# A change to a kernel

A Trainium2 kernel in Tile for eight cores. Each change is traced through the code before it is run; then its result is given, and at the end why.

## The inputs

From the reference program:

~~~python
D_MODEL = 1024
BATCH = 1
SEQ = 2048
DEPTH = 1
DEC_BATCH = 1
DEC_SEQ = 256
PAST_LEN = 128
DA_HEADS = 4
DA_HEAD_DIM = 64
DA_V_DIM = 2 * DA_HEAD_DIM
DA_WIDTH = DA_HEADS * DA_V_DIM
RW_WIDTH = D_MODEL - DA_WIDTH
RW_HEAD = 64
RW_HEADS = RW_WIDTH // RW_HEAD
DECAY_LORA = 64
ICLR_LORA = 64
GATE_LORA = 128
D_FF = 4 * D_MODEL
ROPE_THETA = 10000.0
Q_BLOCK = 128
NORM_EPS = 1e-6
LN_X_EPS = 64e-5
DA_QK_COLS = DA_HEADS * 2 * DA_HEAD_DIM
DA_COLS = 2 * DA_QK_COLS + DA_WIDTH
RW_COLS = 3 * RW_WIDTH + DECAY_LORA + ICLR_LORA + GATE_LORA
IN_COLS = DA_COLS + RW_COLS
kernel_name = "hymba_diffattn_birwkv7_encoder"
_first_inputs = setup_float32
_narrow_inputs = setup_float32
~~~

The reference program's inputs, by name, type and shape, before any split over the cores:

~~~text
x_prompt: bfloat16 [1, 2048, 1024]
x_sample: bfloat16 [1, 256, 1024]
norm1_g: bfloat16 [1, 1024]
w_in: bfloat16 [1, 1024, 3328]
q_norm_g: bfloat16 [1, 64]
k_norm_g: bfloat16 [1, 64]
lam_q1: bfloat16 [1, 64]
lam_k1: bfloat16 [1, 64]
lam_q2: bfloat16 [1, 64]
lam_k2: bfloat16 [1, 64]
subln_g: bfloat16 [1, 128]
mu_prev: bfloat16 [1, 1792]
mu_next: bfloat16 [1, 1792]
w0: bfloat16 [1, 2, 512]
w_up: bfloat16 [1, 2, 64, 512]
a0: bfloat16 [1, 2, 512]
a_up: bfloat16 [1, 2, 64, 512]
g_up: bfloat16 [1, 128, 512]
k_k: bfloat16 [1, 512]
k_a: bfloat16 [1, 512]
r_k: bfloat16 [1, 8, 64]
ln_x_g: bfloat16 [1, 512]
ln_x_b: bfloat16 [1, 512]
w_out: bfloat16 [1, 1024, 1024]
norm2_g: bfloat16 [1, 1024]
w_ff1: bfloat16 [1, 1024, 4096]
w_ff2: bfloat16 [1, 4096, 1024]
~~~

## The kernel

This version passes the check below. Parts that the changes do not touch are left out, as marked.

~~~python
import math
from contextlib import ExitStack
import numpy as np
import concourse.bass as bass
from concourse import mybir
from concourse.kernels.custom_comms.mesh import (
    tile_mesh_allgather_device,
    tile_mesh_alltoall_device,
)
F32 = mybir.dt.float32
BF = mybir.dt.bfloat16
FH = mybir.dt.float16
AF = mybir.ActivationFunctionType
OP = mybir.AluOpType
AX = mybir.AxisListType
GROUPS = [list(range(8))]
SHARD = ("core_a", "core_b", "hbm")
CDEC = math.exp(-0.5)
T = 2304
SEGS = [(0, 512), (512, 512), (1024, 512), (1536, 512), (2048, 256)]
def input_shard_spec():
    return {}
def _consts():
    inv = 1.0 / (10000.0 ** (np.arange(0, 64, 2, dtype=np.float32) / 64))
    ang = np.arange(2048, dtype=np.float32)[:, None] * inv[None, :]
    ang = np.concatenate([ang, ang], -1)
    cos = np.cos(ang).T
# ... lines 28 to 40 left out
    i64 = np.concatenate([np.eye(64), np.eye(64)], 0)
    s = np.arange(64)[:, None]
    t = np.arange(64)[None, :]
    mk = np.zeros((2, 128, 320), np.float32)
    for d in range(2):
        lt = (s < t) if d == 0 else (s > t)
        le = (s <= t) if d == 0 else (s >= t)
        row = np.concatenate([le, le, -1.0 * lt, -1.0 * lt.T, -1.0 * lt], 1).astype(np.float32)
# ... lines 49 to 54 left out
    hm[0, 0] = hm[0, 2] = hm[7, 4] = hm[7, 5] = 0
    return cs, cbf, cfh, hm
def kernel(tc, ins, outs, dbg=None):
    nc = tc.nc
# ... lines 59 to 61 left out
    def dump(name, ap):
        if dbg is not None:
            dbg(nc, name, ap)
    cs_np, cbf_np, cfh_np, hm_np = _consts()
    cs_d = nc.inline_tensor(cs_np, "c_rope")
    cbf_d = nc.inline_tensor(cbf_np, "c_bf")
    cfh_d = nc.inline_tensor(cfh_np, "c_fh")
    hm_d = nc.inline_tensor(hm_np, "c_hm")
    V = nc.vector
    A = nc.scalar
    G = nc.gpsimd
    PE = nc.tensor
    SY = nc.sync
    PEE = mybir.EngineType.PE
    E2 = (slice(0, 64), slice(64, 128))
    base = es.enter_context(tc.tile_pool(name="base", bufs=1))
    psum = es.enter_context(tc.tile_pool(name="psum", bufs=1, space=bass.MemoryType.PSUM))
    def ps(tag, dt=F32, n=512):
        nb = {"s": 2, "pv": 1, "e": 1, "ra": 2, "rb": 2}[tag]
        return psum.tile([128, n], dt, tag=tag, bufs=nb, name="ps_" + tag)
    early = tc.alloc_tile_pool(name="early", bufs=1, side="right")
    am = tc.alloc_tile_pool(name="am", bufs=1)
    mid = tc.alloc_tile_pool(name="mid", bufs=1)
    e0 = tc.alloc_tile_pool(name="e0", bufs=1)
    xp = e0.tile([128, 2, 1024], BF, name="xp")
    xs = e0.tile([38, 1024], BF, name="xs")
    x_pr = ins["x_prompt"][0]
    x_sm = ins["x_sample"][0]
    p128 = pid * 128
    p64 = pid * 64
    p32 = pid * 32
    SY.dma_start(out=xp[:, 0, :], in_=x_pr[bass.ds(p128, 128), :])
    g1b = e0.tile([128, 1024], BF, name="g1b")
# ... lines 95 to 97 left out
    cfh = base.tile([128, 256], FH, name="cfh")
# ... lines 99 to 112 left out
    colb = base.tile([128, 16], BF, name="colb")
    colb2 = base.tile([128, 4], BF, name="colb2")
    V.memset(colb[:, 0:5], 0.0)
    hmk = base.tile([128, 6], F32, name="hmk")
    with nc.allow_non_contiguous_dma("columns"):
        SY.dma_start(out=hmk[:], in_=hm_d[bass.ds(pid, 1), :].partition_broadcast(128))
        for j, nm in ((1, "mu_prev"), (2, "mu_next")):
            src = ins[nm][0]
            SY.dma_start(out=colb2[:, j - 1 : j + 2 : 2], in_=src[1536:1792].rearrange("(j c) -> c j", j=2))
    w = ins["w_in"][0]
    def wload(name, parts, pool=None):
        n = sum(p[1] for p in parts)
        t_ = (pool or early).tile([128, 8, n], BF, name=name)
        o = 0
        for off, c in parts:
            SY.dma_start(out=t_[:, :, o : o + c], in_=w[:, bass.ds(off, c)].rearrange("(k p) c -> p k c", p=128))
            o += c
        return t_
    w_l = wload("w_l", [(3072, 256)], e0)
    w_rk = wload("w_rk", [(pid * 64 + 1536, 64), (pid * 64 + 2048, 64)])
    w_vv = wload("w_vv", [(pid * 64 + 2560, 64)])
    w_qk = wload("w_qk", [(pid * 64, 64), (pid * 64 + 512, 64)])
    w_vd = wload("w_vd", [((pid // 2) * 128 + 1024, 128)])
    with nc.allow_non_contiguous_dma("columns"):
        for j, nm in ((1, "mu_prev"), (2, "mu_next")):
            src = ins[nm][0]
            for h in range(2):
                SY.dma_start(out=colb[E2[h], j : j + 1], in_=src[bass.ds(p64 + 512 * h, 64)].unsqueeze(1))
            SY.dma_start(out=colb[0:64, j + 2 : j + 3], in_=src[bass.ds(p64 + 1024, 64)].unsqueeze(1))
        for d in range(2):
# ... lines 143 to 149 left out
    colf = base.tile([128, 32], F32, name="colf")
# ... lines 151 to 161 left out
    wup = base.tile([128, 2, 64], BF, name="wup")
    SY.dma_start(out=wup[0:64, :, :], in_=ins["w_up"][0][:, :, bass.ds(p64, 64)].rearrange("d r c -> r d c"))
    SY.dma_start(out=wup[64:128, :, :], in_=ins["a_up"][0][:, :, bass.ds(p64, 64)].rearrange("d r c -> r d c"))
    cbf = base.tile([128, 128 + 128 + 64 + 640 + 512], BF, name="cbf")
# ... lines 166 to 171 left out
    rope = early.tile([128, 2, 2048], FH, name="rope")
    SY.dma_start(out=rope[:], in_=cs_d[:, :, :])
    gup = base.tile([128, 64], BF, name="gup")
    SY.dma_start(out=gup[:], in_=ins["g_up"][0][:, bass.ds(p64, 64)])
    lnb_ = base.tile([128, 2, 64], BF, name="lnb_")
    SY.dma_start(out=lnb_[:, 0, :], in_=ins["ln_x_g"][0][bass.ds(p64, 64)].partition_broadcast(128))
    SY.dma_start(out=lnb_[:, 1, :], in_=ins["ln_x_b"][0][bass.ds(p64, 64)].partition_broadcast(128))
    lamb = base.tile([128, 4, 64], BF, name="lamb")
    for j, nm in enumerate(("lam_q1", "lam_k1", "lam_q2", "lam_k2")):
        SY.dma_start(out=lamb[:, j, :], in_=ins[nm][0].partition_broadcast(128))
    def cf(j, r=slice(0, 128)):
        return colf[r, j : j + 1]
    A.preload_act_table_set("natural_log_exp_and_others")
    def rs_pow(out, in_, epsj, rows=slice(0, 128), tmp=None):
        tmp = out if tmp is None else tmp
        A.activation(out=tmp, in_=in_, func=AF.Ln, bias=cf(epsj, rows))
        A.activation(out=out, in_=tmp, func=AF.Exp, scale=-0.5)
    def sigm(out, in_):
        A.activation(out=in_, in_=in_, func=AF.Ln, bias=1.0)
        A.activation(out=out, in_=in_, func=AF.Exp, scale=-1.0)
    hTA = early.tile([128, 8, 8, 128], FH, name="hTA")
    hTB = early.tile([128, 8, 8, 128], FH, name="hTB")
    hTs = early.tile([128, 8, 256], FH, name="hTs")
    hmA = e0.tile([128, 8, 128], FH, name="hmA")
    hmB = e0.tile([128, 8, 128], FH, name="hmB")
    hmS = e0.tile([128, 8, 32], FH, name="hmS")
    hmC = e0.tile([128, 8, 6], FH, name="hmC")
    hb = e0.tile([128, 3, 1024], FH, name="hb")
    st = e0.tile([128, 8], F32, name="st")
    sqj = e0.tile([128, 1024], F32, name="sqj")
# ... lines 202 to 204 left out
        A.activation(out=sqj[:n, :], in_=src, func=AF.Square, scale=1.0 / 32, accum_out=st[:n, ti : ti + 1])
        rs_pow(st[:n, 3 + ti : 4 + ti], st[:n, ti : ti + 1], 21, slice(0, n))
        V.scalar_tensor_tensor(out=hb[:n, ti, :], in0=src, scalar=st[:n, 3 + ti : 4 + ti], in1=g1b[:n, :], op0=OP.mult, op1=OP.mult)
        for q in range(2):
            pt = ps(("ra", "rb")[q], FH, 4 * n)
# ... lines 210 to 226 left out
    def mucoef(a, b):
        V.tensor_copy(out=colf[:, 1 + 2 * a : 1 + 2 * b], in_=colb2[:] if a == 2 else colb[:, 1:5])
        V.tensor_tensor(out=colf[:, 16 + a : 16 + b], in0=colf[:, 1 + 2 * a : 1 + 2 * b : 2], in1=colf[:, 2 + 2 * a : 2 + 2 * b : 2], op=OP.add)
        V.tensor_scalar(out=colf[:, 16 + a : 16 + b], in0=colf[:, 16 + a : 16 + b], scalar1=-1.0, scalar2=1.0, op0=OP.mult, op1=OP.add)
    mucoef(2, 4)
    mucoef(0, 2)
    V.tensor_copy(out=colf[:, 0:1], in_=colb[:, 0:1])
    V.tensor_copy(out=colf[:, 9:14], in_=colb[:, 9:14])
    V.tensor_scalar(out=colf[0:64, 0:1], in0=colf[0:64, 0:1], scalar1=0.125, scalar2=None, op0=OP.mult)
    V.tensor_scalar(out=colf[:, 9:11], in0=colf[:, 9:11], scalar1=-1.0, scalar2=None, op0=OP.mult)
    V.tensor_scalar(out=colf[:, 20:21], in0=colf[:, 12:13], scalar1=-1.0, scalar2=1.0, op0=OP.mult, op1=OP.add)
    lg = mid.tile([128, 8, 2, 292], FH, name="lg")
    ml = e0.tile([128, 2, 292], FH, name="ml")
    zl = e0.tile([128, 2, 296], FH, name="zl")
    G.memset(zl[:], 0.0)
    for j in range(2):
        pt = ps("s")
        for hm_, c0, n in ((hmA, 0, 128), (hmB, 128, 128), (hmS, 256, 32), (hmC, 288, 6)):
            for k in range(8):
                PE.matmul(pt[:, c0 : c0 + n], w_l[:, k, j * 128 : j * 128 + 128], hm_[:, k, :], start=(k == 0), stop=(k == 7))
        A.copy(out=zl[:, j, 1:261].rearrange("p (t f) -> p t f", t=2)[:, :, 0:128], in_=pt[:, 0:256].rearrange("p (t f) -> p t f", t=2))
        A.copy(out=zl[:, j, 261:293], in_=pt[:, 256:288])
        V.tensor_tensor(out=zl[:, j, 0:261:130], in0=pt[:, 288:291], in1=hmk[:, 0:3], op=OP.mult)
        V.tensor_tensor(out=zl[:, j, 129:260:130], in0=pt[:, 291:293], in1=hmk[:, 3:5], op=OP.mult)
        V.tensor_tensor(out=zl[:, j, 293:294], in0=pt[:, 293:294], in1=hmk[:, 5:6], op=OP.mult)
        m_ = ml[:, j, :]
        jj = 2 + j
        V.tensor_scalar(out=m_, in0=zl[:, j, 1:293], scalar1=cf(16 + jj), scalar2=None, op0=OP.mult)
        V.scalar_tensor_tensor(out=m_, in0=zl[:, j, 0:292], scalar=cf(1 + 2 * jj), in1=m_, op0=OP.mult, op1=OP.add)
        V.scalar_tensor_tensor(out=m_, in0=zl[:, j, 2:294], scalar=cf(2 + 2 * jj), in1=m_, op0=OP.mult, op1=OP.add)
        le = e0.tile([128, 292], F32, tag="le", name="le")
# ... lines 258 to 266 left out
    dm = mid.tile([128, 6, 128], FH, name="dm")
    V.memset(dm[:], 0.0)
    for q in range(3):
        cc_ = (16, 1, 2)[q]
        for h in range(2):
            hc = slice(h * 64, h * 64 + 64)
            V.tensor_scalar(out=dm[0:64, q, hc], in0=idh[0:64, 0:64], scalar1=colf[0:64, cc_ : cc_ + 1], scalar2=None, op0=OP.mult)
            V.tensor_scalar(out=dm[64:128, 3 + q, hc], in0=idh[64:128, 64:128], scalar1=colf[64:128, cc_ : cc_ + 1], scalar2=None, op0=OP.mult)
    dv = mid.tile([64, 3, 64], FH, name="dv")
    for q in range(3):
        cc_ = (17, 3, 4)[q]
        V.tensor_scalar(out=dv[:, q, :], in0=idh[0:64, 0:64], scalar1=colf[0:64, cc_ : cc_ + 1], scalar2=None, op0=OP.mult)
    Z = {}
    for nm, rows in (("rk", 128), ("v", 64)):
        Z[nm] = mid.tile([rows, 2312], FH, name="z_" + nm)
        for c in (0, 2050, 2308):
            G.memset(Z[nm][:, c : c + 2], 0.0)
    gss = mid.tile([128, 256], FH, name="gss")
    vt = mid.tile([128, 18, 64], BF, name="vt")
    qaug = am.tile([128, T], FH, name="qaug")
    kaug = am.tile([128, T], FH, name="kaug")
    V.memset(qaug[64:128, :], 0.0)
    V.memset(kaug[64:128, :], 0.0)
    V.memset(kaug[64:65, :], 1.0)
    vda = am.tile([128, 18, 130], BF, name="vda")
    G.memset(vda[:, :, 128:129], 1.0)
    y0 = mid.tile([128, 18, 64], BF, name="y0")
    reff = mid.tile([128, T], BF, name="reff")
    pq_ = mid.tile([128, 36, 192], BF, name="pq_")
    V.memset(pq_[:, :, 0:128], 0.0)
    gS = mid.tile([128, 36], F32, name="gS")
    bon = mid.tile([128, 18], F32, name="bon")
    zst = mid.tile([128, 36, 64], BF, name="zst")
    zal = mid.tile([128, 36, 64], BF, name="zal")
    oa = [base.tile([128, 8, 128], BF, name="oa%d" % t) for t in range(2)]
    orw = base.tile([128, 8, 2, 64], BF, name="orw")
    osm = base.tile([32, 8, 192], BF, name="osm")
    osw = base.tile([128, 2, 64], BF, name="osw")
    e0.release()
    el = tc.alloc_tile_pool(name="el", bufs=1)
    tr = tc.alloc_tile_pool(name="tr", bufs=1)
    def as_seg(ap, i):
        return ap.rearrange("p (r f) -> p r f", r=4) if i < 4 else ap
    def seg_rhs(i, k):
        if i < 2:
            return hTA[:, 4 * i : 4 * i + 4, k, :]
        if i < 4:
            return hTB[:, 4 * i - 8 : 4 * i - 4, k, :]
        return hTs[:, k, :]
    def seg_l(i, rows):
        if i < 2:
            return lg[rows, 4 * i : 4 * i + 4, 0, 0:128]
        if i < 4:
            return lg[rows, 4 * i - 8 : 4 * i - 4, 0, 130:258]
        return lg[rows, :, 0, 260:292]
    def proj(wt, i, n, m, tag="s"):
        pt = ps(tag)
        for k in range(8):
            PE.matmul(as_seg(pt[:m, :n], i), wt[:, k, :], seg_rhs(i, k), start=(k == 0), stop=(k == 7))
        return pt
    def zoff(i):
        return 2 + SEGS[i][0] + (2 if i == 4 else 0)
    def inproj(i):
        s0, n = SEGS[i]
        for j, (nm, wt, m) in enumerate((("rk", w_rk, 128), ("v", w_vv, 64))):
            pt = proj(wt, i, n, m, ("ra", "rb")[j])
            A.copy(out=Z[nm][:, zoff(i) : zoff(i) + n], in_=pt[:m, :n])
    QB = 1
    def qkproj(i):
        s0, n = SEGS[i]
        pq = proj(w_qk, i, n, 128)
        sq = early.tile([128, 512], BF, tag="qsqk", name="qsqk", bufs=QB)
        A.activation(out=sq[:, :n], in_=pq[:, :n], func=AF.Square, scale=0.125)
        pss = ps("pv")
        PE.matmul(pss[:, :n], bd1, sq[:, :n], start=True, stop=True)
        lnv = early.tile([128, 512], F32, tag="qyr", name="qyr", bufs=QB)
        rs_pow(lnv[:, :n], pss[:, :n], 21)
        xn = early.tile([128, 512], FH, tag="qxn", name="qxn", bufs=QB)
        V.scalar_tensor_tensor(out=xn[:, :n], in0=pq[:, :n], scalar=cf(0), in1=lnv[:, :n], op0=OP.mult, op1=OP.mult)
        pr = ps("s")
        PE.matmul(pr[:, :n], perm, xn[:, :n], start=True, stop=True)
        r0 = s0 if i < 4 else 0
        t1 = early.tile([128, 512], FH, tag="qkk", name="qkk", bufs=QB)
        V.tensor_tensor(out=t1[:, :n], in0=pr[:, :n], in1=rope[:, 1, r0 : r0 + n], op=OP.mult)
        G.tensor_tensor(out=xn[:, :n], in0=xn[:, :n], in1=rope[:, 0, r0 : r0 + n], op=OP.mult)
        V.tensor_tensor(out=t1[:, :n], in0=t1[:, :n], in1=xn[:, :n], op=OP.add)
        SY.dma_start(out=qaug[0:64, s0 : s0 + n], in_=t1[0:64, :n])
        SY.dma_start(out=kaug[0:64, s0 : s0 + n], in_=t1[64:128, :n])
    def vproj(i):
        b0 = SEGS[i][0] // 128
        nb = SEGS[i][1] // 128
        pt = ps(("ra", "rb")[i % 2])
        for b in range(nb):
            for k in range(8):
                if i < 2:
                    lh = hTA[:, b0 + b, k, :]
                elif i < 4:
                    lh = hTB[:, b0 + b - 8, k, 0:128]
                else:
                    lh = hTs[:, k, b * 128 : b * 128 + 128]
                PE.matmul(pt[:, b * 128 : b * 128 + 128], lh, w_vd[:, k, :], start=(k == 0), stop=(k == 7))
        A.copy(out=vda[:, b0 : b0 + nb, 0:128], in_=pt[:, : nb * 128].rearrange("p (b c) -> p b c", c=128))
    def tt(nm, dt=FH, n=512, bufs=None):
        return el.tile([128, n], dt, tag=nm, name=nm, bufs=bufs)
    def elem(i):
# ... lines 372 to 374 left out
        N = slice(0, n)
        r2 = tt("r2", bufs=2)
        k2 = tt("k2", bufs=2)
        z = Z["rk"]
        o = zoff(i)
        pk = ps("s")
        pr_ = ps("s")
        for q in range(3):
            oo = o + (0, -1, 1)[q]
            PE.matmul(pk[:, N], dm[:, 3 + q, :], z[:, oo : oo + n], start=(q == 0), stop=(q == 2))
        A.copy(out=k2[:, N], in_=pk[:, N])
        for q in range(3):
            oo = o + (0, -1, 1)[q]
            PE.matmul(pr_[:, N], dm[:, q, :], z[:, oo : oo + n], start=(q == 0), stop=(q == 2))
        V.tensor_copy(out=r2[:, N], in_=pr_[:, N])
        pw = ps("e")
        PE.matmul(as_seg(pw[:, N], i) if i < 4 else pw[:, N].rearrange("p (r f) -> p r f", r=8), wup[0:64, :, :].rearrange("p d c -> p (d c)"), seg_l(i, E2[0]), start=True, stop=True)
        sg = tt("sg", F32)
        A.activation(out=sg[:, N], in_=pw[:, N], func=AF.Exp, bias=cf(9), scale=-1.0)
        pa = ps("e")
        PE.matmul(as_seg(pa[:, N], i) if i < 4 else pa[:, N].rearrange("p (r f) -> p r f", r=8), wup[64:128, :, :].rearrange("p d c -> p (d c)"), seg_l(i, E2[1]), start=True, stop=True)
        a_ = tt("a_", bufs=2)
        ae = tt("yr", F32)
        A.activation(out=ae[:, N], in_=pa[:, N], func=AF.Exp, bias=cf(10), scale=-1.0)
        sigm(sg[:, N], sg[:, N])
        sigm(a_[:, N], ae[:, N])
        lc = tt("lc", F32)
        V.tensor_tensor_scan(out=lc[:, N], data0=rst[:, N], data1=sg[:, N], initial=0.0, op0=OP.mult, op1=OP.add)
        lo, hi = (0, 32) if i < 4 else (32, 36)
        A.activation(out=gS[0:64, c0 : c0 + nch], in_=lc[0:64, 63:n:64], func=AF.Exp, scale=-CDEC)
        ne = nch - 1 if c0 + nch == hi else nch
        sl0 = lo + hi - 2 - (c0 + ne - 1)
        A.activation(out=gS[64:128, sl0 : sl0 + ne], in_=lc[64:128, (ne - 1) * 64 + 63 :: -64], func=AF.Exp, scale=-CDEC)
        ew = tt("ew", BF)
        A.activation(out=ew[:, N], in_=sg[:, N], func=AF.Exp, scale=CDEC)
        V.tensor_tensor(out=lc[64:128, N], in0=lc[64:128, N], in1=sg[64:128, N], op=OP.subtract)
        sqk = tt("sqk", BF)
        A.activation(out=sqk[:, N], in_=k2[:, N], func=AF.Square, scale=cf(11))
        pss = ps("e")
        PE.matmul(pss[:, N], bd1, sqk[:, N], start=True, stop=True)
        lnk = tt("lnk", F32)
        rs_pow(lnk[:, N], pss[:, N], 22)
        er = tt("er", BF)
        ea = tt("ea", BF)
        ek = tt("ek", BF)
        A.activation(out=er[:, N], in_=lc[:, N], func=AF.Exp, scale=cf(24))
        A.activation(out=ek[:, N], in_=lc[:, N], func=AF.Exp, scale=cf(25))
        V.tensor_tensor(out=ea[:, N], in0=er[:, N], in1=ew[:, N], op=OP.mult)
        kk = tt("kk")
        V.scalar_tensor_tensor(out=kk[:, N], in0=k2[:, N], scalar=cf(11), in1=lnk[:, N], op0=OP.mult, op1=OP.mult)
        ak = tt("ak")
        V.tensor_scalar(out=ak[:, N], in0=a_[:, N], scalar1=cf(12), scalar2=cf(20), op0=OP.mult, op1=OP.add)
        V.tensor_tensor(out=ak[:, N], in0=ak[:, N], in1=k2[:, N], op=OP.mult)
        V.tensor_tensor(out=a_[:, N], in0=a_[:, N], in1=kk[:, N], op=OP.mult)
        pb = tt("pb", BF)
        G.tensor_tensor(out=pb[:, N], in0=r2[:, N], in1=ak[:, N], op=OP.mult)
        ra = tr.tile([128, 2, n], BF, tag="RA%d" % i, name="RA")
        bt = tr.tile([128, n], BF, tag="Bt%d" % i, name="Bt")
        kt = tr.tile([128, n], BF, tag="Kt%d" % i, name="Kt")
        V.tensor_tensor(out=ra[:, 1, N], in0=kk[:, N], in1=ea[:, N], op=OP.mult)
        V.tensor_tensor(out=bt[:, N], in0=a_[:, N], in1=ek[:, N], op=OP.mult)
        V.tensor_tensor(out=kt[:, N], in0=ak[:, N], in1=ek[:, N], op=OP.mult)
        V.tensor_tensor(out=ra[:, 0, N], in0=r2[:, N], in1=er[:, N], op=OP.mult)
        nb = n // 128
        b0 = s0 // 128
        pv_ = ps("pv")
        for b in range(nb):
            for q in range(3):
                oo = o + (0, -1, 1)[q] + b * 128
                PE.matmul(pv_[:, b * 64 : b * 64 + 64], Z["v"][:, oo : oo + 128], dv[:, q, :], start=(q == 0), stop=(q == 2))
        A.copy(out=vt[:, b0 : b0 + nb, :], in_=pv_[:, : nb * 64].rearrange("p (b c) -> p b c", c=64))
        for b in range(nb):
            PE.matmul(pv_[:, 256 + b : 257 + b], pb[:, b * 128 : b * 128 + 128], colb[:, 13:14], start=True, stop=True)
        V.tensor_copy(out=bon[:, b0 : b0 + nb], in_=pv_[:, 256 : 256 + nb])
        return ra, bt, kt
    evac_n = [0]
    def evac(out, in_):
        evac_n[0] += 1
        if evac_n[0] % 8 in (1, 4, 6):
            V.tensor_copy(out=out, in_=in_)
        else:
            A.copy(out=out, in_=in_)
    def rwbatch(groups):
        st_ = []
        for ng, i, gi, (ra, bt, kt) in groups:
            st_.append(dict(n=ng % 4, i=i, gi=gi, ra=ra, bt=bt, kt=kt, gb=SEGS[i][0] // 128 + gi * 2))
        def scores(g):
            ra, bt, kt = g["ra"], g["bt"], g["kt"]
            t_ = g["n"]
            g["RH"] = tr.tile([128, 2, 2, 128], BF, tag="RH%d" % t_, name="RH")
            g["TK"] = tr.tile([128, 2, 2, 2, 64], BF, tag="TK%d" % t_, name="TK")
            g["S"] = tr.tile([128, 2, 2, 192], BF, tag="S%d" % t_, name="Sb")
            g["X"] = [tr.tile([128, 2, 192], BF, tag="L%d1%d" % (t_, d), name="Xb") for d in range(2)]
            for d in range(2):
                G.tensor_copy(out=g["X"][d][:, :, 128:192], in_=i64.unsqueeze(1).broadcast_to([128, 2, 64]))
            for bi in range(2):
                lb = g["gi"] * 2 + bi
                tok = slice(lb * 128, lb * 128 + 128)
                for d in range(2):
                    sc = ps(("ra", "rb")[d])
                    dr = E2[d]
                    for e in range(2):
                        ch = slice(lb * 128 + e * 64, lb * 128 + e * 64 + 64)
                        er = E2[e]
                        PE.matmul(sc[er, :].rearrange("p (a b) -> p a b", a=2)[:, :, 0:64], bt[dr, ch], ra[dr, :, ch], start=True, stop=True)
# ... lines 480 to 483 left out
                pt = ps("ra", BF, 1024)
# ... lines 485 to 496 left out
        def makv(g):
            bk = [ps("ra"), ps("rb")]
            for bi in range(2):
                for d in range(2):
                    for e in range(2):
                        er = E2[e]
                        PE.matmul(bk[e][er, (bi * 2 + d) * 64 : (bi * 2 + d) * 64 + 64], g["S"][er, bi, d, 128:192], vt[er, g["gb"] + bi, :], start=True, stop=True)
            for e in range(2):
                er = E2[e]
                evac(g["RH"][er, :, :, 64:128], bk[e][er, 0:256].rearrange("p (b d c) -> p b d c", b=2, d=2))
        def level(g, lv):
            wd = (192, 192, 192, 192, 128, 64)[lv]
            cur = g["cur"]
            bk = [ps("ra"), ps("rb")]
            nx = [tr.tile([128, 2, 192], BF, tag="L%d%d%d" % (g["n"], lv % 2, p), name="Lv") for p in range(2)]
            with tc.manual_schedule(engines={PEE}):
                for bi in range(2):
                    for u in range(2):
                        for p in range(2):
                            d, e = (u, p) if lv % 2 == 0 else (p, u)
                            X, XT, TT_, XTT = cur[bi, d, e]
# ... lines 518 to 540 left out
        def tx(g):
            bk = [ps("ra"), ps("rb")]
            for bi in range(2):
                for d in range(2):
                    for e in range(2):
                        er = E2[e]
                        PE.matmul(bk[e][er, (bi * 2 + d) * 128 : (bi * 2 + d) * 128 + 128], g["cur"][bi, d, e], g["RH"][er, bi, d, :], start=True, stop=True)
            g["WU"] = tr.tile([128, 2, 2, 128], BF, tag="WU%d" % g["n"], name="WU")
            for e in range(2):
                er = E2[e]
                evac(g["WU"][er, :, :, :], bk[e][er, 0:512].rearrange("p (b d c) -> p b d c", b=2, d=2))
        def pqy(g):
            bk = [ps("ra"), ps("rb")]
            S, wu, TK, gb, i, gi, ra = g["S"], g["WU"], g["TK"], g["gb"], g["i"], g["gi"], g["ra"]
            with tc.manual_schedule(engines={PEE}):
                for bi in range(2):
                    blk = gb + bi
                    for d in range(2):
                        dr = E2[d]
                        sl = bi if d == 0 else 1 - bi
                        for e in range(2):
                            er = E2[e]
                            o = bk[e]
                            oP = o[dr, 128 + sl * 64 : 192 + sl * 64]
                            oQ = o[dr, 256 + sl * 64 : 320 + sl * 64]
                            PE.matmul(o[dr, bi * 64 : bi * 64 + 64], wu[er, bi, d, 0:64], S[er, bi, d, 0:64], start=True, stop=True)
                            PE.matmul(oP, wu[er, bi, d, 0:64], TK[er, bi, 0, d, :], start=True, stop=False)
                            PE.matmul(oP, i64[er, :], i64[er, :], start=False, stop=True)
                            PE.matmul(oQ, TK[er, bi, 1, d, :], vt[er, blk, :], start=True, stop=False)
                            PE.matmul(oQ, TK[er, bi, 0, d, :], wu[er, bi, d, 64:128], start=False, stop=True)
                    for e in range(2):
                        er = E2[e]
                        o = bk[e][er, 384 + bi * 64 : 448 + bi * 64]
                        for d in range(2):
                            PE.matmul(o, S[er, bi, d, 64:128], vt[er, blk, :], start=(d == 0), stop=False)
                            PE.matmul(o, S[er, bi, d, 0:64], wu[er, bi, d, 64:128], start=False, stop=(d == 1))
            lo, hi = (0, 32) if i < 4 else (32, 36)
            for e in range(2):
                for d in range(2):
                    dr = E2[d]
                    f0 = gb * 2 + e if d == 0 else lo + hi - 1 - ((gb + 1) * 2 + e)
                    dst = pq_[dr, f0 : f0 + 3 : 2, d * 64 : d * 64 + 64 + (128 - 64 * d)]
                    if d == 0:
# ... lines 584 to 586 left out
                    evac(dst, bk[e][dr, 128:384].rearrange("p (q s c) -> p s q c", q=2, s=2))
                rr = ra[:, 0, gi * 256 : gi * 256 + 256].rearrange("p (b f) -> p b f", b=2)[:, :, e * 64 : e * 64 + 64]
                ro = reff[:, gb * 128 : gb * 128 + 256].rearrange("p (b f) -> p b f", b=2)[:, :, e * 64 : e * 64 + 64]
                V.tensor_tensor(out=ro, in0=bk[e][:, 0:128].rearrange("p (b f) -> p b f", b=2), in1=rr, op=OP.add)
                er = E2[e]
                evac(y0[er, gb : gb + 2, :], bk[e][er, 384:512].rearrange("p (b c) -> p b c", b=2))
        return [
            [lambda g=g: scores(g)] + [lambda g=g, lv=lv: level(g, lv) for lv in range(5)] + [lambda g=g: makv(g), lambda g=g: level(g, 5), lambda g=g: tx(g), lambda g=g: pqy(g)]
            for g in st_
        ]
    def chain(lo, hi, a, b):
        if a == lo:
            G.memset(zst[:, lo, :], 0.0)
        for s in range(a, b):
            pz = ps("ra")
            with tc.manual_schedule(engines={PEE}):
                PE.matmul(pz[:, 0:64], idb, pq_[:, s, 128:192], start=True, stop=False)
                PE.matmul(pz[:, 0:64], pq_[:, s, 0:128], zst[:, s, :], start=False, stop=True)
            V.tensor_scalar(out=zst[:, s + 1, :], in0=pz[:, 0:64], scalar1=gS[:, s : s + 1], scalar2=None, op0=OP.mult)
    def align(lo, hi):
        G.tensor_copy(out=zal[0:64, lo:hi, :], in_=zst[0:64, lo:hi, :])
        rev = slice(hi - 1, None if lo == 0 else lo - 1, -1)
        V.tensor_copy(out=zal[64:128, lo:hi, :], in_=zst[64:128, rev, :])
    def post(b0, nb, pp):
        pz = ps("rb")
        pg = ps("ra")
        for b in range(nb):
            for e in range(2):
                c = (b0 + b) * 2 + e
                PE.matmul(pz[E2[e], b * 64 : b * 64 + 64], reff[:, c * 64 : c * 64 + 64], zal[:, c, :], start=True, stop=True)
        for b in range(nb):
            if b0 < 8:
                lh = lg[:, b0 + b, 1, 0:128]
            elif b0 < 16:
                lh = lg[:, b0 + b - 8, 1, 130:258]
            else:
                lh = gss[:, b * 128 : b * 128 + 128]
            PE.matmul(pg[:, b * 64 : b * 64 + 64], lh, gup[:], start=True, stop=True)
        bs = slice(b0, b0 + nb)
        N = slice(0, nb)
        def t3(nm, dt):
            return pp.tile([128, 8, 64], dt, tag=nm, name=nm)
        def bc(ap):
            return ap.unsqueeze(2).broadcast_to([128, nb, 64])
        def bc2(ap):
            return ap.unsqueeze(1).broadcast_to([128, nb, 64])
        y = t3("py", F32)
        V.tensor_tensor(out=y[:, N, :], in0=pz[:, : nb * 64].rearrange("p (b c) -> p b c", c=64), in1=y0[:, bs, :], op=OP.add)
        s_ = pp.tile([128, 32], F32, tag="pst", name="pst")
        V.tensor_reduce(out=s_[:, 0:nb], in_=y[:, N, :], axis=AX.X, op=OP.add)
        V.tensor_scalar(out=s_[:, 0:nb], in0=s_[:, 0:nb], scalar1=1.0 / 64, scalar2=None, op0=OP.mult)
        V.tensor_tensor(out=y[:, N, :], in0=y[:, N, :], in1=bc(s_[:, 0:nb]), op=OP.subtract)
        y2 = t3("py2", F32)
        A.activation(out=y2[:, N, :], in_=y[:, N, :], func=AF.Square, scale=0.125)
        V.tensor_reduce(out=s_[:, 8 : 8 + nb], in_=y2[:, N, :], axis=AX.X, op=OP.add)
        rs_pow(s_[:, 16 : 16 + nb], s_[:, 8 : 8 + nb], 23)
        V.tensor_tensor(out=y2[:, N, :], in0=y[:, N, :], in1=bc(s_[:, 16 : 16 + nb]), op=OP.mult)
        V.tensor_tensor(out=y2[:, N, :], in0=y2[:, N, :], in1=bc2(lnb_[:, 0, :]), op=OP.mult)
        vb = t3("pvb", F32)
        G.tensor_tensor(out=vb[:, N, :], in0=vt[:, bs, :], in1=bc(bon[:, bs]), op=OP.mult)
        G.tensor_tensor(out=vb[:, N, :], in0=vb[:, N, :], in1=bc2(lnb_[:, 1, :]), op=OP.add)
        V.tensor_tensor(out=y2[:, N, :], in0=y2[:, N, :], in1=vb[:, N, :], op=OP.add)
        oo = orw[:, :, b0 // 8, :] if b0 < 16 else osw[:]
        V.tensor_tensor(out=oo, in0=pg[:, : nb * 64].rearrange("p (b c) -> p b c", c=64), in1=y2[:, N, :], op=OP.mult)
        if b0 == 16:
            for b in range(2):
                for s4 in range(4):
                    SY.dma_start(out=osm[:, b * 4 + s4, 128:192], in_=osw[s4 * 32 : s4 * 32 + 32, b, :])
    tl = {}
    def hp(f, *args):
        with tc.high_priority():
            return f(*args)
    inproj(0)
    inproj(1)
    qkproj(0)
# ... lines 662 to 664 left out
    inproj(2)
    inproj(3)
    tl[0] = hp(elem, 0)
    qkproj(2)
    vproj(2)
    tl[3] = hp(elem, 3)
    qkproj(3)
    vproj(3)
    inproj(4)
    G.tensor_copy(out=gss[:].rearrange("p (r f) -> p r f", r=8), in_=lg[:, :, 1, 260:292])
    qkproj(4)
    vproj(4)
    for i in (1, 2, 4):
        tl[i] = elem(i)
    early.release()
    wo_p = tc.alloc_tile_pool(name="wo_p", bufs=1, side="right")
    w_o = wo_p.tile([128, 8, 1024], BF, name="w_o")
    SY.dma_start(out=w_o[:], in_=ins["w_out"][0].rearrange("(k p) c -> p k c", p=128))
    rp = [wo_p.tile([128, 8, 128], BF, name="rp%d" % t) for t in range(2)]
    rrw = wo_p.tile([128, 8, 2, 64], BF, name="rrw")
    rsm = wo_p.tile([32, 8, 192], BF, name="rsm")
    attp = tc.alloc_tile_pool(name="attp", bufs=1, side="right")
    def attn(q0, nq, k0, nk, kb0):
        nqb = nq // 128
        nkc = (nk + 511) // 512
# ... lines 690 to 692 left out
        def p1(qb, c):
            if not st:
                st["mx"] = attp.tile([128, 4, 4], F32, tag="mx", name="mx", bufs=2)
            pt = ps("s")
            PE.matmul(pt[:, :kc], qaug[:, q0 + qb * 128 : q0 + qb * 128 + 128], kaug[:, k0 + c * 512 : k0 + c * 512 + kc], start=True, stop=True)
            V.tensor_reduce(out=st["mx"][:, qb, c : c + 1], in_=pt[:, :kc], axis=AX.X, op=OP.max)
        def p1e():
            nmh = attp.tile([128, 4], FH, tag="nmh", name="nmh", bufs=2)
            V.tensor_reduce(out=nmh[:, :nqb], in_=st["mx"][:, :nqb, :nkc], axis=AX.X, op=OP.max, negate=True)
            pm = ps("pv")
            for qb in range(nqb):
                PE.matmul(pm[64:65, qb * 128 : qb * 128 + 128], nmh[:, qb : qb + 1], idh, start=True, stop=True)
            A.copy(out=qaug[64:65, q0 : q0 + nq], in_=pm[64:65, :nq])
        def p2(k):
            if k == 0:
                st["P"] = attp.tile([128, 16, 512], BF, tag="P", name="P", bufs=2)
            pt = ps("s")
            PE.matmul(pt[:, :nq], kaug[:, k0 + k * 128 : k0 + k * 128 + 128], qaug[:, q0 : q0 + nq], start=True, stop=True)
            A.activation(out=st["P"][:, k, :nq], in_=pt[:, :nq], func=AF.Exp)
        ql = 128 if nk > 256 else 32
        def pv(qi):
            po = ps("pv")
            for k in range(nkt):
                PE.matmul(po[:ql, 0:129], st["P"][:, k, qi * ql : qi * ql + ql], vda[:, kb0 + k, 0:129], start=(k == 0), stop=(k == nkt - 1))
            rc = attp.tile([128, 1], F32, tag="rc", name="rc", bufs=4)
            V.reciprocal(out=rc[:ql, :], in_=po[:ql, 128:129])
            qb = q0 // 128 + qi
            oo = oa[qb // 8][:, qb % 8, :] if nk > 256 else osm[:, qi, 0:128]
            A.activation(out=oo, in_=po[:ql, 0:128], func=AF.Copy, scale=rc[:ql, :])
        return (
            [lambda qb=qb, c=c: p1(qb, c) for qb in range(nqb) for c in range(nkc)],
            p1e,
            [lambda k=k: p2(k) for k in range(nkt)],
            [lambda qi=qi: pv(qi) for qi in range(nq // ql)],
        )
    sa = attn(2048, 256, 2048, 256, 16)
    ga = [attn(g * 512, 512, 0, 2048, 0) for g in range(4)]
    def att_prog():
        for f in sa[0] + [sa[1]] + sa[2] + sa[3]:
            f()
        yield
        for j, f in enumerate(ga[0][0]):
            f()
            if j % 2 == 1:
                yield
        ga[0][1]()
        for g in range(4):
            for j in range(16):
                ga[g][2][j]()
                if g < 3:
                    ga[g + 1][0][j]()
                if g > 0 and j % 4 == 3:
                    ga[g - 1][3][j // 4]()
                if j == 15 and g < 3:
                    ga[g + 1][1]()
                if j == 15 and g == 2:
                    tile_mesh_alltoall_device(tc, rp[0][:], oa[0][:], "R p S c -> S p R c", replica_groups=GROUPS)
                yield
        for f in ga[3][3]:
            f()
    ap_ = att_prog()
    def att(n):
        for _ in range(n):
            next(ap_, None)
    order = [(0, 0), (3, 1), (0, 1), (3, 0), (1, 0), (2, 1), (1, 1), (2, 0), (4, 0)]
    start = [0, 1, 3, 5, 10, 11, 13, 15, 20]
    chain_after = {1: (0, 32, 0, 4), 3: (0, 32, 4, 8), 5: (0, 32, 8, 12), 7: (0, 32, 12, 31), 8: (32, 36, 32, 35)}
    progs = {}
    for step in range(30):
        for gidx, (i, gi) in enumerate(order):
            k = step - start[gidx]
            if k < 0 or k >= 10:
                continue
            if k == 0:
                progs[gidx] = rwbatch([(gidx, i, gi, tl[i])])[0]
            hp(progs[gidx][k])
            if k == 9 and gidx in chain_after:
                hp(chain, *chain_after[gidx])
        if step >= 2:
            att(3)
    tr.release()
    el.release()
    pp = tc.alloc_tile_pool(name="pp", bufs=2)
    with tc.high_priority():
        align(0, 32)
        post(0, 8, pp)
        post(8, 8, pp)
        align(32, 36)
        post(16, 2, pp)
    pp.release()
    mid.release()
    tile_mesh_alltoall_device(tc, rsm[:], osm[:], "R p S c -> S p R c", replica_groups=GROUPS)
    tile_mesh_alltoall_device(tc, rrw[:], orw[:], "R p S t c -> S p R t c", replica_groups=GROUPS)
    att(100)
    tile_mesh_alltoall_device(tc, rp[1][:], oa[1][:], "R p S c -> S p R c", replica_groups=GROUPS)
    wf = tc.alloc_tile_pool(name="wf", bufs=1)
    x1 = wf.tile([128, 3, 1024], F32, name="x1")
    h2T = wf.tile([128, 8, 288], FH, name="h2T")
    u2 = wf.tile([128, 32, 288], BF, name="u2")
    xr = wf.tile([128, 3, 1024], BF, name="xr")
    g2b = wf.tile([128, 1024], BF, name="g2b")
    sub = wf.tile([128, 128], BF, name="sub")
    sm = wf.tile([128, 64], F32, name="sm")
# ... lines 796 to 799 left out
    SY.dma_start(out=g2b[:], in_=ins["norm2_g"][0].partition_broadcast(128))
    G.tensor_scalar(out=sub[:], in0=sub[:], scalar1=0.8, scalar2=None, op0=OP.mult)
    lamt = wf.tile([128, 2, 64], F32, name="lamt")
    V.tensor_tensor(out=lamt[:, 0, :], in0=lamb[:, 0, :], in1=lamb[:, 1, :], op=OP.mult)
    V.tensor_tensor(out=lamt[:, 1, :], in0=lamb[:, 2, :], in1=lamb[:, 3, :], op=OP.mult)
    lams = wf.tile([128, 4], F32, name="lams")
    V.tensor_reduce(out=lams[:, 0:2], in_=lamt[:], axis=AX.X, op=OP.add)
    A.activation(out=lams[:, 0:2], in_=lams[:, 0:2], func=AF.Exp)
    V.tensor_tensor(out=lams[:, 2:3], in0=lams[:, 1:2], in1=lams[:, 0:1], op=OP.subtract)
    V.tensor_scalar(out=lams[:, 2:3], in0=lams[:, 2:3], scalar1=0.2, scalar2=None, op0=OP.subtract)
    neglam = lams[:, 2:3]
    wf1 = tc.alloc_tile_pool(name="wf1", bufs=1)
    w1 = []
    for c in range(4):
        w1.append(wf1.tile([128, 8, 1024], BF, name="w1_%d" % c))
        SY.dma_start(out=w1[c][:], in_=ins["w_ff1"][0][:, c * 1024 : (c + 1) * 1024].rearrange("(k p) c -> p k c", p=128))
    TC = {0: 0, 2: 128, 1: 160}
    def front(ti):
        n = 128 if ti < 2 else 32
        tcs = slice(TC[ti], TC[ti] + n)
        def src(r):
            return rp[ti][:, r, :] if ti < 2 else rsm[:, r, 0:128]
        od = wf.tile([128, 4, 128], F32, tag="od", name="od")
        mx_ = wf.tile([128, 1024], BF, tag="mxd", name="mxd")
# ... lines 824 to 826 left out
        for h in range(4):
            A.activation(out=mx_[:n, h * 128 : h * 128 + 128], in_=od[:n, h, :], func=AF.Square, scale=128**-0.5, accum_out=sm[:n, o_ + h : o_ + h + 1])
        rs_pow(sm[:n, o_ + 4 : o_ + 8], sm[:n, o_ : o_ + 4], 21, slice(0, n))
        for h in range(4):
            V.scalar_tensor_tensor(out=mx_[:n, h * 128 : h * 128 + 128], in0=od[:n, h, :], scalar=sm[:n, o_ + 4 + h : o_ + 5 + h], in1=sub[:n, :], op0=OP.mult, op1=OP.mult)
        rwsrc = rrw[:, :, ti, :] if ti < 2 else rsm[:, :, 128:192]
        G.tensor_copy(out=mx_[:n, 512:1024].rearrange("p (r c) -> p r c", r=8), in_=rwsrc)
        mt = wf.tile([128, 8, 128], BF, tag="mt", name="mt")
        for q in range(2):
            pt = ps("rb", BF, 1024)
            for k in range(4):
                PE.transpose(pt[:, k * n : k * n + n], mx_[:n, (q * 4 + k) * 128 : (q * 4 + k + 1) * 128], idb[:n, :n])
            evac(mt[:, q * 4 : q * 4 + 4, 0:n], pt[:, : 4 * n].rearrange("p (k n) -> p k n", k=4))
        for hf in range(2):
            po = ps("ra")
            for k in range(8):
                PE.matmul(po[:n, :], mt[:, k, 0:n], w_o[:, k, hf * 512 : hf * 512 + 512], start=(k == 0), stop=(k == 7))
            V.tensor_tensor(out=x1[:n, ti, hf * 512 : hf * 512 + 512], in0=po[:n, :], in1=xr[:n, ti, hf * 512 : hf * 512 + 512], op=OP.add)
        h2 = wf.tile([128, 1024], FH, tag="mxd", name="h2")
        A.activation(out=h2[:n, :], in_=x1[:n, ti, :], func=AF.Square, scale=1.0 / 32, accum_out=sm[:n, o_ + 12 : o_ + 13])
        rs_pow(sm[:n, o_ + 13 : o_ + 14], sm[:n, o_ + 12 : o_ + 13], 21, slice(0, n))
        V.scalar_tensor_tensor(out=h2[:n, :], in0=x1[:n, ti, :], scalar=sm[:n, o_ + 13 : o_ + 14], in1=g2b[:n, :], op0=OP.mult, op1=OP.mult)
        for q in range(2):
            pt = ps("rb", FH, 1024)
# ... lines 851 to 853 left out
    def ff1(c0, n, nm):
        m = 0
        while m < 32:
            mm = min(nm, 32 - m)
            pu = ps("ra")
# ... lines 859 to 863 left out
            ur = wf.tile([128, 512], FH, tag="ur", name="ur")
# ... lines 865 to 874 left out
    def w2load(pool, c):
        t_ = pool.tile([128, 32, 256], BF, name="w2_%d" % c)
        SY.dma_start(out=t_[:], in_=w2src[:, :, c * 256 : (c + 1) * 256])
        w2.append(t_)
    w2p = tc.alloc_tile_pool(name="w2p", bufs=1, side="right")
# ... lines 880 to 885 left out
    wf2 = tc.alloc_tile_pool(name="wf2", bufs=1)
    w2load(wf2, 2)
    w2load(wf2, 3)
    ogp = tc.alloc_tile_pool(name="ogp", bufs=1, side="right")
    ob = xr
    for pc in range(4):
        for mh in range(2):
# ... lines 893 to 896 left out
            ft = ogp.tile([128, 288], BF, tag="ft", name="ft", bufs=2)
            A.copy(out=ft[:], in_=pu[:, 0:288])
            pt = ps("ra", BF, 1024)
# ... lines 900 to 906 left out
        og = ogp.tile([128, 8, 2, 256], BF, tag="og", name="og", bufs=1)
        ogs = ogp.tile([32, 8, 256], BF, tag="ogs", name="ogs", bufs=1)
# ... lines 909 to 921 left out
~~~

## The check

Each version is built for the chip and then run in the instruction-level simulator with its race detector on. The run must end, and the outputs must be finite and agree with the reference within bounds. A version can fail by a data race, a semaphore race, a deadlock, NaN or inf, wrong values, a read of memory that it has not written, or a refusal by the build. The simulator fills memory that was never written with NaN and refuses most reads of bytes that still belong to an earlier tile. Tile gives a tile its slot at its first write; tiles of one tag take their slots in the order in which the code first writes them, while other ready work may be reordered; a deadlock over slots is found when the kernel is built.

## Change 1, to the kernel above

~~~diff
--- before.py
+++ after.py
@@ -77,7 +77,7 @@
     base = es.enter_context(tc.tile_pool(name="base", bufs=1))
     psum = es.enter_context(tc.tile_pool(name="psum", bufs=1, space=bass.MemoryType.PSUM))
     def ps(tag, dt=F32, n=512):
-        nb = {"s": 2, "pv": 1, "e": 1, "ra": 2, "rb": 2}[tag]
+        nb = {"s": 3, "pv": 1, "ra": 2, "rb": 2}[tag]
         return psum.tile([128, n], dt, tag=tag, bufs=nb, name="ps_" + tag)
     early = tc.alloc_tile_pool(name="early", bufs=1, side="right")
     am = tc.alloc_tile_pool(name="am", bufs=1)
@@ -297,12 +297,12 @@
     gS = mid.tile([128, 36], F32, name="gS")
     bon = mid.tile([128, 18], F32, name="bon")
     zst = mid.tile([128, 36, 64], BF, name="zst")
-    zal = mid.tile([128, 36, 64], BF, name="zal")
     oa = [base.tile([128, 8, 128], BF, name="oa%d" % t) for t in range(2)]
     orw = base.tile([128, 8, 2, 64], BF, name="orw")
     osm = base.tile([32, 8, 192], BF, name="osm")
     osw = base.tile([128, 2, 64], BF, name="osw")
     e0.release()
+    pp = tc.alloc_tile_pool(name="pp", bufs=1)
     el = tc.alloc_tile_pool(name="el", bufs=1)
     tr = tc.alloc_tile_pool(name="tr", bufs=1)
     def as_seg(ap, i):
@@ -387,11 +387,11 @@
             oo = o + (0, -1, 1)[q]
             PE.matmul(pr_[:, N], dm[:, q, :], z[:, oo : oo + n], start=(q == 0), stop=(q == 2))
         V.tensor_copy(out=r2[:, N], in_=pr_[:, N])
-        pw = ps("e")
+        pw = ps("s")
         PE.matmul(as_seg(pw[:, N], i) if i < 4 else pw[:, N].rearrange("p (r f) -> p r f", r=8), wup[0:64, :, :].rearrange("p d c -> p (d c)"), seg_l(i, E2[0]), start=True, stop=True)
         sg = tt("sg", F32)
         A.activation(out=sg[:, N], in_=pw[:, N], func=AF.Exp, bias=cf(9), scale=-1.0)
-        pa = ps("e")
+        pa = ps("s")
         PE.matmul(as_seg(pa[:, N], i) if i < 4 else pa[:, N].rearrange("p (r f) -> p r f", r=8), wup[64:128, :, :].rearrange("p d c -> p (d c)"), seg_l(i, E2[1]), start=True, stop=True)
         a_ = tt("a_", bufs=2)
         ae = tt("yr", F32)
@@ -410,7 +410,7 @@
         V.tensor_tensor(out=lc[64:128, N], in0=lc[64:128, N], in1=sg[64:128, N], op=OP.subtract)
         sqk = tt("sqk", BF)
         A.activation(out=sqk[:, N], in_=k2[:, N], func=AF.Square, scale=cf(11))
-        pss = ps("e")
+        pss = ps("s")
         PE.matmul(pss[:, N], bd1, sqk[:, N], start=True, stop=True)
         lnk = tt("lnk", F32)
         rs_pow(lnk[:, N], pss[:, N], 22)
@@ -603,19 +603,17 @@
                 PE.matmul(pz[:, 0:64], idb, pq_[:, s, 128:192], start=True, stop=False)
                 PE.matmul(pz[:, 0:64], pq_[:, s, 0:128], zst[:, s, :], start=False, stop=True)
             V.tensor_scalar(out=zst[:, s + 1, :], in0=pz[:, 0:64], scalar1=gS[:, s : s + 1], scalar2=None, op0=OP.mult)
-    def align(lo, hi):
-        G.tensor_copy(out=zal[0:64, lo:hi, :], in_=zst[0:64, lo:hi, :])
-        rev = slice(hi - 1, None if lo == 0 else lo - 1, -1)
-        V.tensor_copy(out=zal[64:128, lo:hi, :], in_=zst[64:128, rev, :])
     def post(b0, nb, pp):
         pz = ps("rb")
         pg = ps("ra")
         for b in range(nb):
             for e in range(2):
                 c = (b0 + b) * 2 + e
-                PE.matmul(pz[E2[e], b * 64 : b * 64 + 64], reff[:, c * 64 : c * 64 + 64], zal[:, c, :], start=True, stop=True)
+                cr = (31 if b0 < 16 else 67) - c
+                for d in range(2):
+                    PE.matmul(pz[E2[e], b * 64 : b * 64 + 64], reff[E2[d], c * 64 : c * 64 + 64], zst[E2[d], (c, cr)[d], :], start=(d == 0), stop=(d == 1))
         for b in range(nb):
-            if b0 < 8:
+            if b0 + b < 8:
                 lh = lg[:, b0 + b, 1, 0:128]
             elif b0 < 16:
                 lh = lg[:, b0 + b - 8, 1, 130:258]
@@ -625,7 +623,7 @@
         bs = slice(b0, b0 + nb)
         N = slice(0, nb)
         def t3(nm, dt):
-            return pp.tile([128, 8, 64], dt, tag=nm, name=nm)
+            return pp.tile([128, 4, 64], dt, tag=nm, name=nm)
         def bc(ap):
             return ap.unsqueeze(2).broadcast_to([128, nb, 64])
         def bc2(ap):
@@ -646,7 +644,7 @@
         G.tensor_tensor(out=vb[:, N, :], in0=vt[:, bs, :], in1=bc(bon[:, bs]), op=OP.mult)
         G.tensor_tensor(out=vb[:, N, :], in0=vb[:, N, :], in1=bc2(lnb_[:, 1, :]), op=OP.add)
         V.tensor_tensor(out=y2[:, N, :], in0=y2[:, N, :], in1=vb[:, N, :], op=OP.add)
-        oo = orw[:, :, b0 // 8, :] if b0 < 16 else osw[:]
+        oo = orw[:, b0 % 8 : b0 % 8 + nb, b0 // 8, :] if b0 < 16 else osw[:]
         V.tensor_tensor(out=oo, in0=pg[:, : nb * 64].rearrange("p (b c) -> p b c", c=64), in1=y2[:, N, :], op=OP.mult)
         if b0 == 16:
             for b in range(2):
@@ -674,7 +672,7 @@
     G.tensor_copy(out=gss[:].rearrange("p (r f) -> p r f", r=8), in_=lg[:, :, 1, 260:292])
     qkproj(4)
     vproj(4)
-    for i in (1, 2, 4):
+    for i in (4, 1, 2):
         tl[i] = elem(i)
     early.release()
     wo_p = tc.alloc_tile_pool(name="wo_p", bufs=1, side="right")
@@ -741,11 +739,11 @@
                 ga[g][2][j]()
                 if g < 3:
                     ga[g + 1][0][j]()
-                if g > 0 and j % 4 == 3:
-                    ga[g - 1][3][j // 4]()
+                if g > 0 and j in (1, 3, 5, 7):
+                    ga[g - 1][3][j // 2]()
                 if j == 15 and g < 3:
                     ga[g + 1][1]()
-                if j == 15 and g == 2:
+                if j == 8 and g == 2:
                     tile_mesh_alltoall_device(tc, rp[0][:], oa[0][:], "R p S c -> S p R c", replica_groups=GROUPS)
                 yield
         for f in ga[3][3]:
@@ -754,9 +752,15 @@
     def att(n):
         for _ in range(n):
             next(ap_, None)
-    order = [(0, 0), (3, 1), (0, 1), (3, 0), (1, 0), (2, 1), (1, 1), (2, 0), (4, 0)]
+    order = [(0, 0), (3, 1), (0, 1), (3, 0), (4, 0), (1, 0), (2, 1), (1, 1), (2, 0)]
     start = [0, 1, 3, 5, 10, 11, 13, 15, 20]
-    chain_after = {1: (0, 32, 0, 4), 3: (0, 32, 4, 8), 5: (0, 32, 8, 12), 7: (0, 32, 12, 31), 8: (32, 36, 32, 35)}
+    after = {
+        1: [(chain, 0, 32, 0, 4)],
+        3: [(chain, 0, 32, 4, 8)],
+        4: [(chain, 32, 36, 32, 35), (post, 16, 2, pp)],
+        6: [(chain, 0, 32, 8, 12)],
+        8: [(chain, 0, 32, 12, 24), (post, 4, 4, pp), (post, 8, 4, pp), (chain, 0, 32, 24, 31)],
+    }
     progs = {}
     for step in range(30):
         for gidx, (i, gi) in enumerate(order):
@@ -766,19 +770,16 @@
             if k == 0:
                 progs[gidx] = rwbatch([(gidx, i, gi, tl[i])])[0]
             hp(progs[gidx][k])
-            if k == 9 and gidx in chain_after:
-                hp(chain, *chain_after[gidx])
+            if k == 9:
+                for a_ in after.get(gidx, ()):
+                    hp(*a_)
         if step >= 2:
             att(3)
+    with tc.high_priority():
+        post(0, 4, pp)
+        post(12, 4, pp)
     tr.release()
     el.release()
-    pp = tc.alloc_tile_pool(name="pp", bufs=2)
-    with tc.high_priority():
-        align(0, 32)
-        post(0, 8, pp)
-        post(8, 8, pp)
-        align(32, 36)
-        post(16, 2, pp)
     pp.release()
     mid.release()
     tile_mesh_alltoall_device(tc, rsm[:], osm[:], "R p S c -> S p R c", replica_groups=GROUPS)
~~~

### Trace

1. The hunks in order:
   - `ps`: tag `s` goes from 2 to 3 banks and tag `e` disappears.
   - `zal` leaves `mid`; pool `pp` opens under `el`, with bufs=1.
   - `elem`: `pw`, `pa` and `pss` move from `e` to `s`.
   - `align` is removed. The `pz` matmul in `post` splits into two K=64 matmuls, on partitions 0-63 and 64-127, reading `zst[.., c]` and `zst[.., cr]`.
   - `post`: per-block choice of `lh`, tiles of 4 blocks, `orw` slice `b0 % 8 : b0 % 8 + nb`.
   - `elem` order becomes (4, 1, 2).
   - `att_prog`: pv of the previous group at j = 1, 3, 5, 7; the `rp[0]` exchange at j == 8.
   - `order` puts (4,0) at index 4; `after` runs chains and posts inside the step loop; `post(0,4)` and `post(12,4)` follow it.

2. PSUM count. Before: 2+1+1+2+2 = 8 banks. After: 3+1+2+2 = 8. `pw` is first written after `pk` and `pr_`. `pa` and `pss` come later, and each tile is consumed by one ACT operation. The order of first writes follows the code, and no `s` tile waits on a later one. The printed lines have no other `ps("e")`; parts of `elem`, `scores`, `level`, `front` and `ff1` are left out. Closed as far as printed.

3. SBUF space. `zal` gives back 36*64*2 = 4608 bytes per partition. The new `pp` takes 3*1024 + 128 = 3200 bytes during the step loop. That part of the left stack shrinks. The releases run `tr`, `el`, `pp`, `mid`, the reverse of allocation. Closed.

4. Does the moved (4,0) collide in rwbatch tags? Index 4 has n = 0, starts at step 10 and ends at 19. Index 0 used n = 0 in steps 0-9, and index 8 uses it in 20-29. `tl[4]` exists before the loop. Step 29 is inside `range(30)`, so index 8 reaches k == 9. Closed.

5. Are chain inputs produced first?
   - Index 1 finishes at step 10: slots 0-3 need chunks 0-3 from (0,0) and 31-28 from (3,1).
   - Index 3 finishes at 14: slots 4-7 need (0,1) and (3,0).
   - Index 6 finishes at 22: slots 8-11 need chunks 8-11 from (1,0), done at 20, and 23-20 from (2,1).
   - Index 8 finishes at 29: the rest needs (1,1), done at 24, and (2,0).
   - Index 4: slots 32-34 need only (4,0).

   All are written before they are read.

6. Are `zst` slots written before `post` reads them? `chain(…, 12, 24)` writes up to `zst[24]`. `post(4,4)` takes c = 8..15 and cr = 23..16; `post(8,4)` takes c = 16..23 and cr = 15..8. `chain(24,31)` then writes 25..31. `post(0,4)` takes c = 0..7 and cr = 31..24, and `post(12,4)` the mirror. For `post(16,2)`, c = 32..35 and cr = 67-c = 35..32, all in the chain's range with `zst[32]` from the memset. The old reversal, `hi - 1` downwards, gives the same mapping, so the mathematics matches. Closed.

7. Shapes in `post`. `nb` is at most 4, so `[128, 4, 64]` holds it. `pst` columns 0, 8 and 16 do not overlap. `post(12,4)` writes `orw[:, 4:8, 1, :]` and `post(4,4)` writes `orw[:, 4:8, 0, :]`; the four calls cover both halves. `lg` index `b0 + b - 8` is 4..7 for b0 = 12. Closed.

8. Attention order. At g == 2, j = 1, 3, 5, 7 run `ga[1][3]`, so `oa[0]` blocks 4-7 are traced before the exchange at j == 8; blocks 0-3 came at g == 1. P has two slots, and the previous group's last pv precedes the next group's first p2. Closed.

9. Pool waits. `post` holds one `rb` and one `ra` bank. The following chain takes the other `ra`, or waits on a `post` that depends only on earlier work. No cycle is visible.

10. The new matmul itself: `pz[E2[e], b * 64 : ...], reff[E2[d], ...], zst[E2[d], (c, cr)[d], :], start=(d == 0), stop=(d == 1)`. The operands start on partition 0 or 64 on both sides, so each is legal. For b = 0, e = 0, d = 0 uses array rows 0-63 and d = 1 rows 64-127, and both write `pz[0:64, 0:64]`: the same bank, quadrants and columns. The next pair writes `pz[64:128, 0:64]`, again from both row tiles. The last b repeats this at column 192 when nb = 4. Before, one K=128 matmul covered all rows.

11. Is anything ordering the two row tiles? The Trainium skill's PSUM page says different row tiles cannot access one bank at the same time and that software must synchronise them; it reports `PSUM_COLLISION`, or silently wrong sums for narrow outputs. The two matmuls are neighbours in the code, with no wait of their own on the first one's completion before the second starts. Tile gives two TensorE instructions queue order only, which is stated to be insufficient across row tiles. The tensor-engine page explains that tiles in disjoint row groups run about 4 ns apart, while a 64-column matmul lasts longer, so they overlap.

12. Could completion order rescue it? That page says matmuls start and end in program order, but overlap remains, and the collision is about simultaneous access. Compare `makv`, `tx` and `pqy`: each uses `bk[e]` with rows `er`, one bank per row tile, and printed `scores` matmuls use one bank per d. `elem` mixes K=64 and K=128 in `pv_`, but those share rows 0-63 and so are not disjoint row groups. Only the new `post` accumulates from two disjoint row tiles into one bank. The suspicion stands.

13. A second exposure? d = 0 and d = 1 read different `zst` slots, and `post` has no `manual_schedule`. But a later b's `start=True` writes the same bank of the same tile, so the queue order that Tile gives keeps it from slipping between them and clearing the bits of the quadrant.

14. Weighing: layout, slots, chain order and space hold. The row-tile collision in `pz` occurs in every `post` call, first in `post(16, 2, pp)`, independent of schedule. The forecast is an unordered access pair in one PSUM bank.

Verdict before the run: it fails with a data race (chance of passing: 14 in 100).

### Result

The version failed with a data race.

~~~text
concourse.bass_interp.WorkerRaceCondition: Worker process crashed during simulation: 1 (exit code 1), 2 (exit code 1), 3 (exit code 1), 4 (exit code 1), 5 (exit code 1), 6 (exit code 1), 7 (exit code 1), 8 (exit code 1)
Worker 1 raised bass_rust.PsumBankConflict: PSUM bank conflict (core 0): PE WRITE(ps_rb_4200) and the earlier PE WRITE(ps_rb_4200) both use PSUM bank 3, partitions 64-95, and nothing orders them: the earlier instruction is PE instruction #4382 and engine PE is only synchronized with PE instructions through #4364. PSUM collision: two Tensor Engine matmuls from different row tiles (stationary operands at SBUF partitions 0 and 64, tiling mode 64x64) write the same PSUM bank quadrant (partitions 64-127 and 64-127) without ordering. The PE array runs different row tiles of one tiling mode concurren [cut]
Prior Instruction I-4204 :  PE Matmult out=[dt.float32@ps_rb_4200_set+32768:[[512, 64], [1, 64]]] in=[dt.bfloat16@zst_429_set+2112:[[2304, 64], [1, 64]], dt.bfloat16@reff_424_set+2112:[[2304, 64], [1, 64]]] start_tensor_calc=True stop_tensor_calc=False tile_size=(64, 64) tile_position=(0, 64) ldweights=False  layer=timed_kernel
Current Instruction I-4205 :  PE Matmult out=[dt.float32@ps_rb_4200_set+32768:[[512, 64], [1, 64]]] in=[dt.bfloat16@zst_429_set+149632:[[2304, 64], [1, 64]], dt.bfloat16@reff_424_set+149568:[[2304, 64], [1, 64]]] start_tensor_calc=False stop_tensor_calc=True tile_size=(64, 64) tile_position=(64, 64) ldweights=False  layer=timed_kernel
Prior Instruction Traceback:
File "kernel.py", line 775, in kernel
hp(*a_)
File "kernel.py", line 656, in hp
return f(*args)
File "kernel.py", line 614, in post
PE.matmul(pz[E2[e], b * 64 : b * 64 + 64], reff[E2[d], c * 64 : c * 64 + 64], zst[E2[d], (c, cr)[d], :], start=(d == 
~~~

## Trying a fix

Step 11 found it. I-4204 and I-4205 are the d = 0 and d = 1 matmuls of b = 0, e = 1 in `post(16, 2, pp)`, reading `zst` slots 33 and 34 and sharing bank 3. Each row tile needs its own bank, as in `makv`.

~~~diff
--- before.py
+++ after.py
@@ -605,5 +605,5 @@
             V.tensor_scalar(out=zst[:, s + 1, :], in0=pz[:, 0:64], scalar1=gS[:, s : s + 1], scalar2=None, op0=OP.mult)
     def post(b0, nb, pp):
-        pz = ps("rb")
+        pz = [ps("rb"), ps("rb")]
         pg = ps("ra")
         for b in range(nb):
@@ -612,5 +612,5 @@
                 cr = (31 if b0 < 16 else 67) - c
                 for d in range(2):
-                    PE.matmul(pz[E2[e], b * 64 : b * 64 + 64], reff[E2[d], c * 64 : c * 64 + 64], zst[E2[d], (c, cr)[d], :], start=(d == 0), stop=(d == 1))
+                    PE.matmul(pz[d][E2[e], b * 64 : b * 64 + 64], reff[E2[d], c * 64 : c * 64 + 64], zst[E2[d], (c, cr)[d], :], start=True, stop=True)
         for b in range(nb):
             if b0 + b < 8:
@@ -630,5 +630,6 @@
             return ap.unsqueeze(1).broadcast_to([128, nb, 64])
         y = t3("py", F32)
-        V.tensor_tensor(out=y[:, N, :], in0=pz[:, : nb * 64].rearrange("p (b c) -> p b c", c=64), in1=y0[:, bs, :], op=OP.add)
+        V.tensor_tensor(out=y[:, N, :], in0=pz[0][:, : nb * 64].rearrange("p (b c) -> p b c", c=64), in1=y0[:, bs, :], op=OP.add)
+        V.tensor_tensor(out=y[:, N, :], in0=pz[1][:, : nb * 64].rearrange("p (b c) -> p b c", c=64), in1=y[:, N, :], op=OP.add)
         s_ = pp.tile([128, 32], F32, tag="pst", name="pst")
         V.tensor_reduce(out=s_[:, 0:nb], in_=y[:, N, :], axis=AX.X, op=OP.add)
~~~

Each `pz[d]` bank is written by one row tile, and VectorE joins the halves with one PSUM input per add. No accumulation group spans two matmuls. PSUM stays at 8 banks and SBUF is unchanged. The new risk is that `post` holds both `rb` banks; its adds depend only on earlier work, so no slot cycle is visible. A later fault of the reordering could still be hidden. Chance of passing: 82 in 100.

The patched version passed the check.

The run confirms the two-bank split of `pz`, on this build and in the simulator only, as the patched version was not run on a chip. The patch cures the fault: the halves are now separate sums that VectorE joins. It gives up accumulation in PSUM, costs one more add per `post`, and holds both `rb` banks, which later `rb` tiles must wait for. `align` stays removed.

## Why change 1 failed

The Trainium skill's PSUM page decides the case: different row tiles may not access one PSUM bank at the same time, and software must synchronise them. Tile gives two TensorE instructions queue order only. Before the change, a K=128 matmul on `zal` covered all rows, so no second row tile wrote `pz`.

On a chip the fault is real too: the skill page measures error 1004 for such writes at 4 or more fp32 columns, and here there are 64.

The trace in hindsight. Steps 10 and 11 decided it, and both hold: two row tiles into one `pz` region with nothing but queue order between them.

Step 12's claim that only the new `post` does this rests partly on `level` and `scores`, which are partly left out; step 2 also notes unprinted parts.

The result settles the collision in `post(16, 2, pp)`, on the e = 1 pair. The e = 0 pair that step 10 took as its example, which needs `zst[35]`, the last chain slot, is not the one reported.

To carry over. When a K=128 matmul is split into accumulating halves on partitions 0-63 and 64-127, check whether both halves write one PSUM bank and quadrant. Queue order on TensorE does not keep different row tiles of one tiling mode apart, whether or not they accumulate or share columns.
